# A change to a kernel

A Trainium2 kernel in raw Bass. Each change is traced through the code before it is run; then its result is given, and at the end why.

## The inputs

From the reference program:

~~~python
D_MODEL = 1024
BATCH = 1
SEQ = 256
DEPTH = 2
GRID_W = 64
CTX_LEN = 256
D_MIX = D_MODEL
HEAD_DIM = 64
CONV_CH = D_MIX // 4
CONV_K = 3
ATT_HEADS = D_MIX // 2 // HEAD_DIM
ATT_KV_HEADS = 2
ATT_GROUP = ATT_HEADS // ATT_KV_HEADS
WINDOW = 128
BLOCK = 128
GLA_HEADS = D_MIX // 4 // HEAD_DIM
GLA_DK = HEAD_DIM
GLA_DV = HEAD_DIM
GLA_RANK = 16
GLA_NORMALIZER = 16.0
GLA_CHUNK = 32
D_FF = ((8 * D_MODEL + 3 * 256 - 1) // (3 * 256)) * 256
N_MOD = 6
ROPE_BASE = 10000.0
EPS = 1e-6
COL_SIZES = (CONV_CH, CONV_CH, CONV_CH,
             ATT_HEADS * HEAD_DIM, ATT_KV_HEADS * HEAD_DIM, ATT_KV_HEADS * HEAD_DIM,
             GLA_HEADS * GLA_DK, GLA_HEADS * GLA_DK, GLA_HEADS * GLA_DV, GLA_HEADS * GLA_DV,
             2 * GLA_RANK)
N_IN = sum(COL_SIZES)
COL_SPLITS = tuple(int(v) for v in np.cumsum(COL_SIZES)[:-1])
N_MEM = 256
MLSTM_HEADS = 4
MLSTM_HEAD_DIM = D_MODEL // 16
MLSTM_WIDTH = MLSTM_HEADS * MLSTM_HEAD_DIM
MLSTM_CHUNK = 64
MLSTM_CONV = 4
def setup_inputs(seed=0):
    out = dict(first_inputs(seed))
    for name, value in second_inputs(seed + 1).items():
        if name != "x":
            out[name + "_2"] = value
    return out
def setup_inputs(seed=0):
    import zlib
    import numpy as np
    out = dict(_drawn_inputs(seed))
    spreads = {}
    factors = {'attn_sink': 3.886,
     'gla_norm_g': 3.989,
     'mlstm_b_i_2': 51.435,
     'conf_ln_b_2': 3.094,
     'norm_xattn_w_2': 3.54,
     'norm_final_w_2': 8.481,
     'mlstm_norm_w_2': 3.621}
    for name, (base, spread) in spreads.items():
        noise = np.random.default_rng([zlib.crc32(name.encode()), seed]).standard_normal(out[name].shape)
        drawn = base * np.exp(spread * noise) if base else spread * noise
        out[name] = __import__('jax').numpy.asarray(drawn.astype(out[name].dtype))
    for name, factor in factors.items():
        out[name] = (out[name] * factor).astype(out[name].dtype)
    return out
~~~

## The kernel

This version passes the check below. Parts that the changes do not touch are left out, as marked.

~~~python
from contextlib import ExitStack
import numpy as np
import concourse.bass as bass
from concourse import mybir
F32 = mybir.dt.float32
F32R = mybir.dt.float32r
U8 = mybir.dt.uint8
ALU = mybir.AluOpType
ACT = mybir.ActivationFunctionType
AX = mybir.AxisListType
P = 128
D = 1024
KT = D // P
T = 256
TT = T // P
EPS = 1e-6
DEPTH = 2
FF = 2816
FT = FF // P
HD = 64
N_EXP = 8
PIECE = 2048
SLOTS = 6
SPLITS = 3
AHEAD = 2
FFN_PIECES = FT + 2 * FT // 4
MOD_PIECES = 6 * D // 256
EARLY = 8
NEG = -1.0e30
# ... lines 30 to 33 left out
    at, n = {}, 0
    for layer in range(DEPTH):
# ... lines 36 to 38 left out
    for layer in range(DEPTH):
# ... lines 40 to 43 left out
        at[name, 0] = (n, n + width)
# ... lines 45 to 63 left out
    at = [n for n, kind in enumerate(kinds) if kind == "split"]
    return at[s] if s < len(at) else s - len(at) + len(kinds)
def build(nc, A, y_out):
    with ExitStack() as ctx:
        place = {"at": -(-nc.sbuf_base // 32) * 32}
        def sb(name, shape, dt=F32, over=None):
# ... lines 70 to 76 left out
        hT = sb("hT", [P, KT, 2 * T])
        h_lo = sb("h_lo", [P, KT, 2 * T], F32R, over="hT")
        mixT = sb("mixT", [P, KT, 2 * T])
        mix_lo = sb("mix_lo", [P, KT, 2 * T], F32R, over="mixT")
        a_hi = sb("a_hi", [P, KT, 2 * T], F32R)
        Z = sb("Z", [P, FT * 2 * T])
        Zr = sb("Zr", [P, FT * 2 * T], F32R, over="Z")
        tok = sb("tok", [P, 4 * 384])
# ... lines 85 to 96 left out
        sc = sb("sc", [P, 96])
# ... lines 98 to 100 left out
        bank = [psum[:, i, :] for i in range(8)]
        Zt = Z[:, :].rearrange("p (f n) -> p f n", n=2 * T)
        hflat = hT[:, :, :].rearrange("p a b -> p (a b)")
        mixflat = mixT[:, :, :].rearrange("p a b -> p (a b)")
        def const(name, lo=0, hi=None):
            a, b = CONST[name]
            return cst[:, a + lo:(b if hi is None else a + hi)]
        def v(name, layer=0, lo=0, hi=None):
            a, b = VEC[name, layer]
            return vec[:, a + lo:(b if hi is None else a + hi)]
        sems, seen = {}, {}
        def sem(name):
            if name not in sems:
                sems[name] = ctx.enter_context(nc.semaphore(name))
            return sems[name]
        def await_next(e, name, n=1):
            k = seen[e.engine, name] = seen.get((e.engine, name), 0) + n
            e.wait_ge(sem(name), k)
        def base(e, name):
            return seen.get((e.engine, name), 0)
        def advance(e, name, n):
            seen[e.engine, name] = base(e, name) + n
        def link(e, ins):
            name = f"own_{str(e.engine).split('.')[-1]}"
            ins.then_inc(sem(name), 1)
            await_next(e, name)
# ... lines 127 to 162 left out
        def mm(pe, *args, last_of=None, **kw):
            ins = pe.matmul(*args, **kw)
            if last_of:
                ins.then_inc(sem(last_of), 1)
            elif stream["release"]:
                ins.then_inc(sem("piece_used"), 1)
                stream["release"] = False
            return ins
# ... lines 171 to 254 left out
        def act_squares(act, n0, n1):
            for k in range(KT):
                act.activation(hT[:, k, n0:n1], xT[:, k, n0:n1], ACT.Square).then_inc(sem("squared"), 1)
        def act_norm(act, n0, n1, segments, split=True, squares=True):
# ... lines 259 to 263 left out
            act.activation(rs, rs, ACT.Exp, scale=-0.5).then_inc(sem("inverse_rms"), 1)
            for k in range(KT if split else 0):
# ... lines 266 to 271 left out
                act.activation(a_hi[:, k, n0:n1], hT[:, k, n0:n1], ACT.Copy).then_inc(sem("h_rounded"), 1)
# ... lines 273 to 289 left out
        def act_split_mix(act, kts, n):
            for k in range(kts):
                act.activation(a_hi[:, k, 0:n], mixT[:, k, 0:n], ACT.Copy).then_inc(sem("mix_rounded"), 1)
# ... lines 293 to 298 left out
        def hid(f, part, of=None):
            at = f * 2 * T + part * T
            return (Zr if of is None else of)[:, at:at + T]
        def pe_ffn(pe, run, off=0, first=False):
            for f in range(FT):
# ... lines 304 to 306 left out
                for half in range(2):
                    for k in range(KT):
                        if first and f == 0 and half == 0:
                            await_next(pe, "h_split")
                        for i, (wp, ap) in enumerate(THREE):
                            last = k == KT - 1 and i == 2
                            mm(pe, bank[2 * (f % 2) + half][:, 0:T],
                               w[wp][:, k * 256 + half * P:k * 256 + (half + 1) * P],
                               h(ap, k, off, off + T), start=k == 0 and i == 0, stop=last,
                               last_of="up" if last and half else None)
                stream["release"] = True
            for q in range(2 * FT):
# ... lines 319 to 323 left out
                for d in range(4):
                    if f == 0 and half == 1:
                        pe.wait_ge(sem("down_added"), run * 8 + d + 1)
                    for i, (wp, ap) in enumerate(THREE):
                        last = f == FT - 1 and i == 2
# ... lines 329 to 332 left out
        def act_ffn(act, run):
            for f in range(FT + 1):
# ... lines 335 to 341 left out
                if f >= 1:
                    act.wait_ge(sem("hidden_full"), run * FT + f)
                    act.activation(hid(f - 1, 0), hid(f - 1, 1, Z), ACT.Copy).then_inc(sem("hidden_rounded"), 1)
            for j in range(FT // 2):
                split_ahead(act, "act")
        def dve_ffn(dve, run, off, gains):
# ... lines 348 to 357 left out
            for j in range(FT // 2):
                split_ahead(dve, "dve")
                if j not in (FT // 4, FT // 2 - 1):
                    continue
                half = int(j > FT // 4)
                for q in range(4 * half, 4 * half + 4):
# ... lines 364 to 485 stand in the diff
        def act_log_sigmoid(act, t):
            await_next(act, "neg_abs")
            link(act, act.activation(t, t, ACT.Exp))
            act.activation(t, t, ACT.Ln, bias=1.0).then_inc(sem("log1p"), 1)
# ... lines 490 to 508 left out
        def pe_mod_piece(pe, m):
# ... lines 510 to 512 left out
            for k in range(KT):
                q = slice(k % 4 * 32, k % 4 * 32 + 32)
                mm(pe, bank[6 + m % 2][q, 0:256], c_mat[:, k, :], w[:, k * 256:(k + 1) * 256], start=k < 4, stop=k >= 4,
                   last_of="mod_sums" if k == KT - 1 else None)
            stream["release"] = True
        def act_mod_rows(act, m, first, rows_at):
            act.wait_ge(sem("mod_sums"), m + 1)
            act.activation(rows_at[:, m - first, :], bank[6 + m % 2][:, 0:256], ACT.Copy).then_inc(sem("mod_rows"), 1)
        def pe_mod_columns(pe, first, n, rows_at):
            pe.wait_ge(sem("mod_rows"), first + n)
            for m in range(first, first + n):
                for j in range(2):
                    mm(pe, bank[7][:, 256 + 4 * m + 2 * j:258 + 4 * m + 2 * j], rows_at[:, m - first, j * P:(j + 1) * P],
                       const("pair"), start=True, stop=True,
                       last_of="mod_columns" if m == first + n - 1 and j == 1 else None)
        def dve_mod_take(dve, first, n):
# ... lines 529 to 534 left out
            for i, name in ((0, "norm1"), (1, "norm2")):
                lo = 8 + 24 * i
# ... lines 537 to 571 left out
        def pe_mod_heads(pe, i):
            if i < len(IN_HEADS[0]):
                pe_mod_piece(pe, IN_HEADS[0][i])
            if i == len(IN_HEADS[0]) + 1:
                pe_mod_columns(pe, EARLY, IN_HEADS[0].stop - EARLY, rows_a)
        def act_mod_heads(act, i):
            if 0 < i <= len(IN_HEADS[0]):
                act_mod_rows(act, IN_HEADS[0][i - 1], EARLY, rows_a)
        def dve_mod_heads(dve, i):
            if i == len(IN_HEADS[0]) + 2:
                await_next(dve, "mod_columns")
                dve_mod_take(dve, EARLY, IN_HEADS[0].stop - EARLY)
# ... lines 584 to 591 left out
        def pe_rope(pe, layer):
            for j in range(5):
                if j >= 4:
                    await_next(pe, "rotated_read")
                mm(pe, bank[j % 4][:, 0:T], const("rot"), Zt[:, 6 + j, 0:T], start=True, stop=True,
                   last_of="rotated")
# ... lines 598 to 605 left out
        def dve_rope_conv(dve, layer):
            for j in range(5):
                await_next(dve, "rotated")
                z, t = Zt[:, 6 + j, 0:T], hT[:, j, 0:T]
                dve.tensor_tensor(t, bank[j % 4][:, 0:T], const("sin"), ALU.mult).then_inc(sem("rotated_read"), 1)
# ... lines 611 to 615 left out
            for c in range(2):
# ... lines 617 to 621 left out
                for j in (1, 2):
                    link(dve, dve.scalar_tensor_tensor(y, U[:, c, 0:ns, j:T + j], w(j), y, ALU.mult, ALU.add))
# ... lines 624 to 650 stand in the diff
        gE = [Z[:, (2 + i) * 1024:(3 + i) * 1024].rearrange("p (c n) -> p c n", c=2) for i in range(2)]
        gA = Z[:, 19 * 512 - 1024:19 * 512 + 1024].rearrange("p (t h n) -> p t h n", t=4, h=4)
        gK = Z[:, 4096:4352].rearrange("p (c n) -> p c n", c=2)
        gKt = Z[:, 4352:4608]
# ... lines 655 to 660 left out
        def pe_gla_gates(pe, layer):
            for t in range(4):
                for d in range(2):
                    ps = bank[t][:, d * 256:(d + 1) * 256]
                    mm(pe, ps, lr_ones[0:17, d, t * P:(t + 1) * P], gate_w[:, layer, d, :], start=True, stop=True,
                       last_of="gates" if d == 1 else None)
            for half in range(2):
                await_next(pe, "log_gates")
                for d in range(2):
                    for c in range(2):
                        for t in (2 * half, 2 * half + 1):
                            mm(pe, bank[4 + 2 * d + c][:, t * P:(t + 1) * P],
                               gG[:, t, d * 256 + c * P:d * 256 + (c + 1) * P],
                               const("tri" if d == 0 else "tri_r"), start=True, stop=True,
                               last_of="decays" if t == 3 else None)
# ... lines 676 to 686 left out
        def dve_gla_gates(dve, layer):
# ... lines 688 to 697 left out
            for g, t_abs in halves:
                await_next(dve, "log1p")
                dve.scalar_tensor_tensor(g, t_abs, -1.0 / 16, g, ALU.mult, ALU.add).then_inc(sem("log_gates"), 1)
# ... lines 701 to 744 left out
        def act_gla_levels(act, layer):
            n = 2 * T if layer == 0 else T
            for i, (l, d) in enumerate(gla_steps()):
                await_next(act, "level_decay")
                e = gE[i % 2][:, :, 0:n]
                act.activation(e, e, ACT.Exp).then_inc(sem("level_exp"), 1)
# ... lines 751 to 905 left out
        def act_gla_norm(act, layer):
# ... lines 907 to 912 left out
            for c in range(2):
                await_next(act, "gla_mean_square")
                link(act, act.activation(gR[:, c, 0:n], bank[4 + c][:, 0:n], ACT.Ln, bias=EPS))
                act.activation(gR[:, c, 0:n], gR[:, c, 0:n], ACT.Exp, scale=-0.5).then_inc(sem("gla_rms"), 1)
            for c in range(2):
                act.activation(gSi[:, c, 0:n], Zt[:, 15 + c, 0:n], ACT.Silu).then_inc(sem("gla_silu"), 1)
# ... lines 919 to 942 left out
        FC = sc[:, 76:84].rearrange("p (t c) -> p t c", t=2)
        BH = Z[:, 18 * 512:18 * 512 + 1536].rearrange("p (h n) -> p h n", h=4)
        FOX_B = [BH, Z[:, 0:1536].rearrange("p (h n) -> p h n", h=4)]
        def mv(t, h):
            return tok[:, t * 768 + h * HD:t * 768 + (h + 1) * HD]
        def fv(t, h):
            return tok[:, t * 768 + 256 + h * HD:t * 768 + 256 + (h + 1) * HD]
        def z2(i):
            return Zt[:, i, 0:T]
# ... lines 952 to 973 left out
        def dve_convs(dve, layer):
            spread = len(B2_WHO) - 4
            def step(g):
# ... lines 977 to 982 left out
                if g == 3:
                    dve.wait_ge(sem("product_out_dve"), base(dve, "product_in_dve"))
# ... lines 985 to 1011 left out
        def pe_b2_gates_ln(pe, layer):
            for c in range(2):
                mm(pe, bank[2][:, 0:T], const("mean"), z2(6 + c), start=c == 0, stop=c == 1,
                   last_of="ln_mean" if c == 1 else None)
# ... lines 1016 to 1019 left out
            for c in range(2):
                await_next(pe, "ln_squared")
                mm(pe, bank[3][:, 0:T], const("mean"), z2(8 + c), start=c == 0, stop=c == 1,
                   last_of="ln_var" if c == 1 else None)
            phase_end(pe)
        def act_b2_gates_ln(act, layer):
            act_log_sigmoid(act, sc[:, 0:24].rearrange("p (t c) -> p t c", t=2))
            for c in range(2):
                await_next(act, "ln_centred")
                act.activation(z2(8 + c), z2(6 + c), ACT.Square).then_inc(sem("ln_squared"), 1)
            await_next(act, "ln_var")
            link(act, act.activation(hT[:, 4, 0:T], bank[3][:, 0:T], ACT.Ln, bias=EPS, scale=4.0))
            act.activation(hT[:, 4, 0:T], hT[:, 4, 0:T], ACT.Exp, scale=-0.5).then_inc(sem("ln_rms"), 1)
# ... lines 1033 to 1039 left out
        def dve_b2_gates_ln(dve, layer):
            bias = v("gate_b", layer).unsqueeze(1).to_broadcast([P, 2, 16])
# ... lines 1042 to 1063 left out
        def dve_decay_columns(dve, B, f0, i0):
            for j in range(4):
# ... lines 1066 to 1069 left out
                if i0 is not None:
                    link(dve, ins)
                    i = [SG[:, t, i0 + j:i0 + j + 1] for t in range(2)]
                    dve.scalar_tensor_tensor(B[:, j, 0:P], const("ident"), i[0], B[:, j, 0:P], ALU.mult, ALU.add)
                    dve.scalar_tensor_tensor(B[:, j, 256:384], const("ident"), i[1], B[:, j, 256:384],
                                             ALU.mult, ALU.add)
        def decay_pairs(B, j, q):
            if q == 0:
                return [(const("tri"), B[:, j, 0:P], P)]
# ... lines 1079 to 1110 stand in the diff
                mm(pe, bank[c][:, 0:T], const("head_mean"), z2(8 + c), start=True, stop=True, last_of="m_mean_square")
            phase_end(pe)
        def act_m_norm(act, layer):
            for c in range(2):
                act.activation(z2(8 + c), z2(6 + c), ACT.Square).then_inc(sem("m_squared"), 1)
                act.activation(z2(4 + c), z2(4 + c), ACT.Sigmoid).then_inc(sem("m_gate"), 1)
            for c in range(2):
                await_next(act, "m_mean_square")
                link(act, act.activation(hT[:, 4 + c, 0:T], bank[c][:, 0:T], ACT.Ln, bias=EPS))
                act.activation(hT[:, 4 + c, 0:T], hT[:, 4 + c, 0:T], ACT.Exp, scale=-0.5).then_inc(sem("m_rms"), 1)
# ... lines 1121 to 1131 left out
        def x_groups(layer):
            g = []
            for j in range(2):
                g += feature_major([z2(2 * j), z2(2 * j + 1)], 0, T, float(P) ** -0.5)
            for j in range(2):
                g += feature_major([z2(4 + 2 * j), z2(5 + 2 * j)], T, 2 * T)
# ... lines 1138 to 1148 stand in the diff
        TOP = sc[:, 48:50].rearrange("p (t e) -> p t e", t=2)
        CMP = mixT[:, 0, 0:128].rearrange("p (t i j) -> p t i j", t=2, i=N_EXP)
        EQ = mixT[:, 1, 0:16].rearrange("p (t e) -> p t e", t=2)
        POS = sc[:, 52:72].rearrange("p (t e) -> p t e", t=2)
# ... lines 1153 to 1203 left out
        def act_router(act):
            await_next(act, "logits_below_max")
            act.activation(EX[:, :, :], EX[:, :, :], ACT.Exp).then_inc(sem("logits_exp"), 1)
            phase_end(act)
        def pe_router(pe):
# ... lines 1209 to 1216 left out
            for b, last in ((1, "tri"), (2, "ones")):
                mm(pe, bank[b][:, 0:N_EXP], const("ones"), RK[:, 0, :], start=True, stop=False)
                mm(pe, bank[b][:, 0:N_EXP], const(last), RK[:, 1, :], start=False, stop=True,
                   last_of="choice_counts" if b == 2 else None)
# ... lines 1221 to 1247 left out
        def act_gather(act, pre, r, i):
# ... lines 1249 to 1252 left out
            act.activation(place_w[i], bank[3][:, 0:T], ACT.Copy).then_inc(sem(pre + "_gates_placed"), 1)
# ... lines 1254 to 1311 left out
        def act_expert(act, pre, r, i, it):
# ... lines 1313 to 1326 left out
            for j in range(PAIRS):
                split_ahead(act, "act", it=it)
                if j == PAIRS // 2 + 1:
                    act.wait_ge(sem(pre + "_down"), r * 2 + 1)
                    act.activation(y_e[:, 0:512], bank[4], ACT.Copy).then_inc(sem(pre + "_y_copied"), 1)
                    act_gather(act, pre, r + 1, 1 - i)
            act.wait_ge(sem(pre + "_down"), r * 2 + 2)
            act.activation(y_e[:, 512:1024], bank[5], ACT.Copy).then_inc(sem(pre + "_y_copied"), 1)
# ... lines 1335 to 1410 left out
        def _(sp):
            sp.dma_start(c_in[:, :], A["c"]).then_inc(sem("c_in"), 16)
            sp.dma_start(cst[:, 0:N_FIRST], A["constants"][:, 0:N_FIRST]).then_inc(sem("consts_in"), 16)
            def load(n, s):
                src = A["stream"][n] if isinstance(n, int) else A["stream"][bass.ds(n, 1)].rearrange("o p c -> (o p) c")
                sp.dma_start(ring[:, s, :], src).then_inc(sem(f"piece_in_{s}"), 16)
            for n in range(2 * SLOTS):
# ... lines 1418 to 1425 left out
                if n == EARLY:
                    sp.dma_start(cst[:, N_FIRST:N_CONST], A["constants"][:, N_FIRST:N_CONST]).then_inc(sem("rest_in"), 16)
                    sp.dma_start(Z[:, 0:2 * LEVELS * P], A["level_masks"]).then_inc(sem("rest_in"), 16)
# ... lines 1429 to 1446 left out
            sp.dma_start(y_out, hT[:, :, 0:T]).then_inc(sem("y_stored"), 16)
            sp.wait_ge(sem("y_stored"), 16)
        @block.tensor
        def _(pe):
            for layer in range(DEPTH):
                n = 2 * T if layer == 0 else T
                if layer == 0:
                    pe_first(pe)
                else:
                    pe_norm(pe, 0, 2 * T)
# ... lines 1457 to 1463 stand in the diff
                pe_gla_out(pe, layer)
                pe_gla_norm(pe, layer)
                pe_products(pe, out_groups(KT, n, gate_gain(layer, 0), 2), "mix_split", "dve")
# ... lines 1467 to 1475 left out
            for layer in range(DEPTH):
                pe_norm(pe, 0, T)
# ... lines 1478 to 1494 stand in the diff
                pe_norm(pe, 0, T)
                if layer == 0:
# ... lines 1497 to 1510 left out
        def _(act):
            for layer in range(DEPTH):
                n = 2 * T if layer == 0 else T
                if layer == 0:
                    act_first(act)
                act_norm(act, 0, 2 * T, b1_segments(layer, 0, 2 * T), squares=layer > 0)
# ... lines 1517 to 1523 stand in the diff
                act_gla_out(act, layer)
                act_gla_norm(act, layer)
# ... lines 1526 to 1536 left out
            for layer in range(DEPTH):
                act_norm(act, 0, T, b2_seg("norm_mix", layer))
                act_outs[layer] = base(act, "product_in_act")
# ... lines 1540 to 1549 stand in the diff
                phase_end(act)
# ... lines 1551 to 1557 stand in the diff
                phase_end(act)
                act_norm(act, 0, T, b2_seg("norm_ffn", layer))
# ... lines 1560 to 1574 left out
        def _(dve):
            for layer in range(DEPTH):
# ... lines 1577 to 1580 left out
                if layer == 0:
                    dve.wait_ge(sem("rest_in"), 48)
                    link(dve, dve.tensor_copy(lvl_mask[:, :, :].rearrange("p l n -> p (l n)"), Z[:, 0:2 * LEVELS * P]))
                dve.memset(lr_ones, 1.0).then_inc(sem("masks_taken"), 1)
# ... lines 1585 to 1591 stand in the diff
                dve_gla_out(dve, layer)
                dve_gla_norm(dve, layer)
# ... lines 1594 to 1604 left out
            for k in range(KT):
                dve.tensor_copy(xT[:, k, 0:T], hT[:, k, 0:T])
            phase_end(dve)
            for layer in range(DEPTH):
                dve_norm(dve, 0, T, b2_seg("norm_mix", layer))
# ... lines 1610 to 1619 stand in the diff
                phase_end(dve)
# ... lines 1621 to 1627 stand in the diff
                phase_end(dve)
                dve_norm(dve, 0, T, b2_seg("norm_ffn", layer))
# ... lines 1630 to 1643 left out
                    phase_end(dve)
            dve_norm(dve, 0, T, [(0, T, (lambda k: v("final2", 0, k, k + 1)), None)], split=False)
# ... lines 1646 to 1651 stand in the diff
EXPERT_PHASES = 41
B1_PHASES = 18
def constants():
# ... lines 1655 to 1673 left out
    after = np.where(r[None, :] >= r[:, None], 0.0, NEG)
# ... lines 1675 to 1693 left out
def by_columns(w, width=256):
    k, n = w.shape
    return w.reshape(k // P, P, n // width, width).transpose(2, 1, 0, 3).reshape(-1, P, PIECE)
# ... lines 1697 to 1708 left out
def rows(x):
    x = np.asarray(x).reshape(1, -1)
    return np.broadcast_to(x, (P, x.shape[1]))
def kernel(**inputs):
# ... lines 1713 to 1715 left out
    pieces = []
    mods = np.concatenate([by_columns(i["w_mod"][l]) for l in range(DEPTH)], 0)
    heads = np.array([64 * h + k for t in range(4) for h in (t, t + 4) for k in range(64)])
    for l in range(DEPTH):
# ... lines 1720 to 1729 stand in the diff
        w = i["w_in_2"][l]
        w = np.concatenate([w[:, 1288:1544], w[:, 1032:1288], w[:, 0:512], w[:, 1024:1032], w[:, 3080:3088],
                            np.zeros((D, 240), np.float32), w[:, 512:1024], w[:, 1544:3080]], 1)
# ... lines 1733 to 1771 left out
    def turned(x):
# ... lines 1773 to 1777 left out
    A = {}
    for name, a in arrays.items():
        A[name] = nc.dram_tensor(f"in_{name}", a.shape, mybir.dt.from_np(a.dtype), kind="ExternalInput").ap()
# ... lines 1781 to 1785 left out
~~~

## The check

Each version is built for the chip and then run in the instruction-level simulator with its race detector on. The run must end, and the outputs must be finite and agree with the reference within bounds. A version can fail by a data race, a semaphore race, a deadlock, NaN or inf, wrong values, a read of memory that it has not written, or a refusal by the build. The simulator fills memory that was never written with NaN and refuses most reads of bytes that still belong to an earlier tile.

## Change 1, to the kernel above

~~~diff
--- before.py
+++ after.py
@@ -364,122 +364,153 @@
                     dve.wait_ge(sem("down"), run * 8 + q + 1)
                     ps, x = bank[4 + q % 4][:, 0:T], xT[:, q, off:off + T]
                     dve.scalar_tensor_tensor(x, ps, gains(q), x, ALU.mult, ALU.add).then_inc(sem("down_added"), 1)
-        BUF, TURN, MIX = 4, 2, 3
-        S = [hT[:, i, 0:512] for i in range(BUF)]
-        PT = [hT[:, BUF + i, 0:512] for i in range(2)]
-        def pe_attention(pe, units, between=lambda i: None):
-            n = len(units)
+        BUF, TURN, MIX = 3, 2, 3
+        def s_buf(pair, i, e):
+            w = 514 if pair["sinks"] else 258
+            return hflat[:, (2 * (i % BUF) + e) * w:(2 * (i % BUF) + e + 1) * w]
+        def pt_buf(pair, j, e):
+            at = (2 * (j % 2) + e) * 512
+            return Z[:, at:at + 512] if pair["sinks"] else hflat[:, 2048 + at // 2:2304 + at // 2]
+        def cols(i, of):
+            at = (i % BUF) * 12 + 2 * of
+            return sc[:, at:at + 2]
+        MAX, NEG_MAX, DEN, FLOOR, NEG_DEN, INV = range(6)
+        def pe_attention(pe, pairs, between=lambda i: None):
+            n = len(pairs)
             s_rd, p_rdy, pt_cp, o_cp = (base(pe, x) for x in ("scores_read", "probs", "probs_turned", "heads_out"))
             for i in range(n + MIX):
                 if i < n:
-                    u = units[i]
-                    if i >= 2:
-                        pe.wait_ge(sem("scores_read"), s_rd + i - 1)
-                    for j, (l, r, m) in enumerate(u["scores"]):
-                        last = j == len(u["scores"]) - 1
-                        mm(pe, bank[(6 if u["apart"] else 0) + i % 2][:, 0:m], l, r, start=j == 0, stop=last,
-                           last_of="scores" if last and not u["apart"] else None)
-                    if u["apart"]:
-                        l, r = u["apart"]
-                        mm(pe, bank[i % 2][:, 0:u["nk"]], l, r, start=True, stop=True, last_of="scores")
+                    p = pairs[i]
+                    if i >= 1:
+                        pe.wait_ge(sem("scores_read"), s_rd + 2 * i)
+                    for j in range(len(p["scores"][0])):
+                        for e in range(2):
+                            l, r, m = p["scores"][e][j]
+                            last = j == len(p["scores"][0]) - 1
+                            mm(pe, bank[(6 if p["apart"] else 0) + e][:, 0:m], l, r, start=j == 0, stop=last,
+                               last_of="scores" if last and not p["apart"] else None)
+                    for e in range(2 if p["apart"] else 0):
+                        l, r = p["apart"][e]
+                        mm(pe, bank[e][:, 0:p["nk"]], l, r, start=True, stop=True, last_of="scores")
                 if 0 <= i - TURN < n:
-                    u, j = units[i - TURN], i - TURN
-                    pe.wait_ge(sem("probs"), p_rdy + j + 1)
-                    if j >= 2:
-                        pe.wait_ge(sem("probs_turned"), pt_cp + j - 1)
-                    for b in range(u["nk"] // P):
-                        ins = pe.transpose(bank[2 + j % 2][:, b * P:(b + 1) * P],
-                                           S[j % BUF][:, b * P:(b + 1) * P], const("ident"))
-                    ins.then_inc(sem("turned"), 1)
+                    p, j = pairs[i - TURN], i - TURN
+                    if j >= 1:
+                        pe.wait_ge(sem("probs_turned"), pt_cp + 2 * j)
+                    for e in range(2):
+                        pe.wait_ge(sem("probs"), p_rdy + 2 * j + e + 1)
+                        for b in range(p["nk"] // P):
+                            ins = pe.transpose(bank[2 + e][:, b * P:(b + 1) * P],
+                                               s_buf(p, j, e)[:, b * P:(b + 1) * P], const("ident"))
+                        ins.then_inc(sem("turned"), 1)
                 if i >= MIX:
-                    u, j = units[i - MIX], i - MIX
-                    pe.wait_ge(sem("probs_turned"), pt_cp + j + 1)
+                    p, j = pairs[i - MIX], i - MIX
+                    pe.wait_ge(sem("probs_turned"), pt_cp + 2 * j + 2)
                     if j >= 2:
                         pe.wait_ge(sem("heads_out"), o_cp + j - 1)
-                    lo, hi = u["rows"]
-                    for b, vt in enumerate(u["v"]):
-                        last = b == len(u["v"]) - 1
-                        mm(pe, bank[4 + j % 2][lo:hi, 0:P], vt, PT[j % 2][:, b * P:(b + 1) * P],
-                           start=b == 0, stop=last, last_of="mixed" if last else None)
+                    nb = p["nk"] // P
+                    for b in range(nb):
+                        for e in range(2):
+                            rows_, at = p["place"][e]
+                            mm(pe, bank[4 + j % 2][rows_, at], p["v"][e][b], pt_buf(p, j, e)[:, b * P:(b + 1) * P],
+                               start=b == 0, stop=b == nb - 1, last_of="mixed" if b == nb - 1 and e else None)
                 between(i)
-            for x in ("scores_read", "probs", "probs_turned", "heads_out"):
-                advance(pe, x, n)
-        def act_attention(act, units, between=lambda i: None):
-            n = len(units)
-            nm, td, mx = (base(act, x) for x in ("neg_max", "turned", "mixed"))
+            advance(pe, "scores_read", 2 * n)
+            advance(pe, "probs", 2 * n)
+            advance(pe, "probs_turned", 2 * n)
+            advance(pe, "heads_out", n)
+        def act_attention(act, pairs, between=lambda i: None):
+            n = len(pairs)
+            nm, td, mx, sk = (base(act, x) for x in ("neg_max", "turned", "mixed", "sink_put"))
             for i in range(n + MIX):
                 if i < n:
-                    u = units[i]
-                    col = (i % BUF) * 8
+                    p = pairs[i]
                     act.wait_ge(sem("neg_max"), nm + i + 1)
-                    if u["apart"]:
-                        act.activation(sc[:, col + 3:col + 4], sc[:, col + 1:col + 2], ACT.Exp)
-                        act.activation(S[i % BUF][:, 0:u["nk"]], S[i % BUF][:, 0:u["nk"]], ACT.Exp,
-                                       bias=sc[:, col + 1:col + 2]).then_inc(sem("exps"), 1)
-                    else:
-                        if u["sink"] is not None:
-                            act.activation(sc[:, col + 3:col + 4], u["sink"], ACT.Exp, bias=sc[:, col + 1:col + 2])
-                        act.activation(S[i % BUF][:, 0:u["nk"]], S[i % BUF][:, 0:u["nk"]], ACT.Exp,
-                                       bias=sc[:, col + 1:col + 2], accum_out=sc[:, col + 2:col + 3])\
+                    if p["apart"]:
+                        act.activation(cols(i, FLOOR), cols(i, NEG_MAX), ACT.Exp)
+                    for e in range(2):
+                        neg = cols(i, NEG_MAX)[:, e:e + 1]
+                        if p["apart"]:
+                            s = s_buf(p, i, e)[:, 0:p["nk"]]
+                            act.activation(s, s, ACT.Exp, bias=neg).then_inc(sem("exps"), 1)
+                            continue
+                        if p["sinks"]:
+                            act.wait_ge(sem("sink_put"), sk + 2 * i + e + 1)
+                        s = s_buf(p, i, e)[:, 0:p["nk"] + (1 if p["sinks"] else 0)]
+                        act.activation(s, s, ACT.Exp, bias=neg, accum_out=cols(i, DEN)[:, e:e + 1])\
                            .then_inc(sem("exps"), 1)
                 if 0 <= i - TURN < n:
-                    u, j = units[i - TURN], i - TURN
-                    act.wait_ge(sem("turned"), td + j + 1)
+                    p, j = pairs[i - TURN], i - TURN
                     if j >= 2:
                         act.wait_ge(sem("mixed"), mx + j - 1)
-                    act.activation(PT[j % 2][:, 0:u["nk"]], bank[2 + j % 2][:, 0:u["nk"]], ACT.Copy)\
-                       .then_inc(sem("probs_turned"), 1)
+                    for e in range(2):
+                        act.wait_ge(sem("turned"), td + 2 * j + e + 1)
+                        act.activation(pt_buf(p, j, e)[:, 0:p["nk"]], bank[2 + e][:, 0:p["nk"]], ACT.Copy)\
+                           .then_inc(sem("probs_turned"), 1)
                 if i >= MIX:
-                    u, j = units[i - MIX], i - MIX
+                    p, j = pairs[i - MIX], i - MIX
                     act.wait_ge(sem("mixed"), mx + j + 1)
-                    lo, hi = u["rows"]
-                    act.activation(u["out"], bank[4 + j % 2][lo:hi, 0:P], ACT.Copy)\
+                    act.activation(p["out"], bank[4 + j % 2][:, 0:p["out"].shape[-1]], ACT.Copy)\
                        .then_inc(sem("heads_out"), 1)
                 between(i)
-            for x in ("neg_max", "turned", "mixed"):
-                advance(act, x, n)
-        def dve_attention(dve, units, between=lambda i: None):
-            n = len(units)
+            advance(act, "neg_max", n)
+            advance(act, "turned", 2 * n)
+            advance(act, "mixed", n)
+            if pairs[0]["sinks"]:
+                advance(act, "sink_put", 2 * n)
+        def dve_attention(dve, pairs, between=lambda i: None):
+            n = len(pairs)
             so, ex, td = (base(dve, x) for x in ("scores", "exps", "turned"))
             for i in range(n + 1):
                 if i < n:
-                    u = units[i]
-                    col = (i % BUF) * 8
-                    dve.wait_ge(sem("scores"), so + i + 1)
-                    if i >= BUF:
-                        dve.wait_ge(sem("turned"), td + i - BUF + 1)
-                    src = bank[6 + i % 2] if u["apart"] else bank[i % 2]
-                    ins = dve.tensor_tensor_reduce(S[i % BUF][:, 0:u["nk"]], src[:, 0:u["nk"]], u["mask"], 1.0,
-                                                   u["init"], ALU.add, ALU.max, sc[:, col:col + 1])
-                    if u["apart"]:
+                    p = pairs[i]
+                    for e in range(2):
+                        dve.wait_ge(sem("scores"), so + 2 * i + (2 if p["apart"] else e + 1))
+                        if i >= BUF:
+                            dve.wait_ge(sem("turned"), td + 2 * (i - BUF) + e + 1)
+                        src = bank[(6 if p["apart"] else 0) + e][:, 0:p["nk"]]
+                        ins = dve.tensor_tensor_reduce(s_buf(p, i, e)[:, 0:p["nk"]], src, p["mask"], 1.0, p["init"][e],
+                                                       ALU.add, ALU.max, cols(i, MAX)[:, e:e + 1])
+                        if not p["apart"]:
+                            ins.then_inc(sem("scores_read"), 1)
+                    if p["apart"]:
                         link(dve, ins)
                     else:
-                        ins.then_inc(sem("scores_read"), 1)
-                        await_next(dve, "scores_read")
-                    dve.tensor_scalar(sc[:, col + 1:col + 2], sc[:, col:col + 1], -1.0, None, ALU.mult)\
-                       .then_inc(sem("neg_max"), 1)
+                        await_next(dve, "scores_read", 2)
+                    dve.tensor_scalar(cols(i, NEG_MAX), cols(i, MAX), -1.0, None, ALU.mult).then_inc(sem("neg_max"), 1)
                 if i >= 1:
-                    u, j = units[i - 1], i - 1
-                    col = (j % BUF) * 8
-                    den = sc[:, col + 2:col + 3]
-                    Sj = S[j % BUF][:, 0:u["nk"]]
-                    dve.wait_ge(sem("exps"), ex + j + 1)
-                    if u["apart"]:
-                        ins = dve.tensor_tensor_reduce(Sj, bank[j % 2][:, 0:u["nk"]], Sj, HD ** -0.5, 0.0, ALU.mult,
-                                                       ALU.add, den)
-                        ins.then_inc(sem("scores_read"), 1)
-                        await_next(dve, "scores_read")
-                        link(dve, dve.tensor_scalar(sc[:, col + 4:col + 5], den, -1.0, None, ALU.mult))
-                        link(dve, dve.tensor_tensor(den, den, sc[:, col + 4:col + 5], ALU.max))
-                        link(dve, dve.tensor_tensor(den, den, sc[:, col + 3:col + 4], ALU.max))
-                    elif u["sink"] is not None:
-                        link(dve, dve.tensor_tensor(den, den, sc[:, col + 3:col + 4], ALU.add))
-                    link(dve, dve.reciprocal(sc[:, col + 5:col + 6], den))
-                    dve.tensor_scalar(Sj, Sj, sc[:, col + 5:col + 6], None, ALU.mult).then_inc(sem("probs"), 1)
+                    p, j = pairs[i - 1], i - 1
+                    den = cols(j, DEN)
+                    for e in range(2 if p["apart"] else 0):
+                        s = s_buf(p, j, e)[:, 0:p["nk"]]
+                        dve.wait_ge(sem("exps"), ex + 2 * j + e + 1)
+                        dve.tensor_tensor_reduce(s, bank[e][:, 0:p["nk"]], s, HD ** -0.5, 0.0, ALU.mult, ALU.add,
+                                                 den[:, e:e + 1]).then_inc(sem("scores_read"), 1)
+                    if p["apart"]:
+                        await_next(dve, "scores_read", 2)
+                        link(dve, dve.tensor_scalar(cols(j, NEG_DEN), den, -1.0, None, ALU.mult))
+                        link(dve, dve.tensor_tensor(den, den, cols(j, NEG_DEN), ALU.max))
+                        link(dve, dve.tensor_tensor(den, den, cols(j, FLOOR), ALU.max))
+                    dve.wait_ge(sem("exps"), ex + 2 * j + 2)
+                    link(dve, dve.reciprocal(cols(j, INV), den))
+                    for e in range(2):
+                        s = s_buf(p, j, e)[:, 0:p["nk"]]
+                        dve.tensor_scalar(s, s, cols(j, INV)[:, e:e + 1], None, ALU.mult).then_inc(sem("probs"), 1)
                 between(i)
             between(n + 1)
-            for x in ("scores", "exps", "turned"):
-                advance(dve, x, n)
+            advance(dve, "scores", 2 * n)
+            advance(dve, "exps", 2 * n)
+            advance(dve, "turned", 2 * n)
+        def pool_sinks(pool, pairs, after):
+            for other in ("pe", "act", "dve"):
+                pool.wait_ge(sem(f"phase_{other}"), after)
+            td = base(pool, "turned")
+            for i, p in enumerate(pairs):
+                for e in range(2):
+                    if i >= BUF:
+                        pool.wait_ge(sem("turned"), td + 2 * (i - BUF) + e + 1)
+                    pool.tensor_copy(s_buf(p, i, e)[:, p["nk"]:p["nk"] + 1], p["sinks"][e])\
+                        .then_inc(sem("sink_put"), 1)
+            advance(pool, "turned", 2 * len(pairs))
         def dve_log_sigmoid_a(dve, z, t):
             link(dve, dve.tensor_scalar(t, z, -1.0, None, ALU.mult))
             dve.tensor_tensor(t, t, z, ALU.min).then_inc(sem("neg_abs"), 1)
@@ -624,27 +655,26 @@
                 link(dve, dve.tensor_tensor(mixT[:, c, 0:ns * T].rearrange("p (s n) -> p s n", s=ns), y, seg(2),
                                             ALU.mult))
             phase_end(dve)
-        def b1_units(layer):
-            units = []
+        HALVES = (slice(0, HD), slice(HD, P))
+        def b1_pairs(layer):
+            pairs = []
             for s in range(2 if layer == 0 else 1):
-                for h in range(8):
-                    g, t = divmod(h, 4)
-                    r0 = g * HD
+                for t in range(4):
                     for q in range(TT):
-                        tq = s * T + q * P
+                        at = slice(s * T + q * P, s * T + (q + 1) * P)
                         keys = (0, 2 * T) if s == 0 else (T, 2 * T)
                         nk = keys[1] - keys[0]
                         if s == 0:
                             mask = const("masks", 0, 512) if q == 1 else const("masks", 384, 896)
                         else:
                             mask = const("masks", 128, 384)
-                        units.append(dict(apart=None,
-                            scores=[(Zt[r0:r0 + HD, 6 + t, tq:tq + P], Zt[r0:r0 + HD, 10, keys[0]:keys[1]], nk)],
-                            nk=nk, mask=mask, init=v("sink", layer, h, h + 1), sink=v("sink", layer, h, h + 1),
-                            v=[tok[:, b * 384 + g * HD:b * 384 + (g + 1) * HD] for b in range(keys[0] // P, keys[1] // P)],
-                            rows=((h % 2) * HD, (h % 2 + 1) * HD),
-                            out=mixT[(h % 2) * HD:(h % 2 + 1) * HD, 2 + h // 2, tq:tq + P]))
-            return units
+                        sinks = [v("sink", layer, h, h + 1) for h in (t, t + 4)]
+                        pairs.append(dict(apart=None, nk=nk, mask=mask, init=sinks, sinks=sinks,
+                            scores=[[(Zt[r, 6 + t, at], Zt[r, 10, keys[0]:keys[1]], nk)] for r in HALVES],
+                            v=[[tok[:, b * 384 + g * HD:b * 384 + (g + 1) * HD] for b in range(keys[0] // P, keys[1] // P)]
+                               for g in range(2)],
+                            place=[(r, slice(0, P)) for r in HALVES], out=mixT[:, 2 + t, at]))
+            return pairs
         gB = [hflat[:, d * 1024:(d + 1) * 1024].rearrange("p (c n) -> p c n", c=2) for d in range(2)]
         gG = hflat[:, 2048:4096].rearrange("p (t c) -> p t c", t=4)
         gM = [Z[:, i * 1024:(i + 1) * 1024].rearrange("p (c n) -> p c n", c=2) for i in range(2)]
@@ -1079,32 +1109,28 @@
             return [(const("tri"), B[:, j, P:384], 256), (const("ones"), B[:, j, 0:P], P)]
         def causal(q):
             return const("masks", 512, 640) if q == 0 else const("masks", 384, 640)
-        def fox_units():
-            units = []
-            for h in range(8):
-                part, j = divmod(h, 4)
-                r = slice((h % 2) * HD, (h % 2 + 1) * HD)
+        def fox_pairs():
+            pairs = []
+            for c in range(4):
                 for q in range(TT):
-                    nk = (q + 1) * P
-                    units.append(dict(apart=None,
-                        scores=[(Zt[r, 10 + h // 2, q * P:(q + 1) * P], Zt[r, 14 + h // 2, 0:nk], nk)]
-                               + decay_pairs(FOX_B[part], j, q),
-                        nk=nk, mask=causal(q), init=3 * NEG, sink=None,
-                        v=[fv(t, h) for t in range(q + 1)], rows=(r.start, r.stop),
-                        out=mixT[r, 4 + h // 2, q * P:(q + 1) * P]))
-            return units
-        def mlstm_units():
-            units = []
-            for h in range(4):
-                r = slice((h % 2) * HD, (h % 2 + 1) * HD)
+                    nk, at = (q + 1) * P, slice(q * P, (q + 1) * P)
+                    pairs.append(dict(apart=None, nk=nk, mask=causal(q), init=[3 * NEG] * 2, sinks=None,
+                        scores=[[(Zt[r, 10 + c, at], Zt[r, 14 + c, 0:nk], nk)]
+                                + decay_pairs(FOX_B[c // 2], 2 * (c % 2) + e, q) for e, r in enumerate(HALVES)],
+                        v=[[fv(t, 2 * c + e) for t in range(q + 1)] for e in range(2)],
+                        place=[(r, slice(0, P)) for r in HALVES], out=mixT[:, 4 + c, at]))
+            return pairs
+        def mlstm_pairs():
+            pairs = []
+            for c in range(2):
                 for q in range(TT):
-                    nk = (q + 1) * P
-                    units.append(dict(
-                        apart=(Zt[r, h // 2, q * P:(q + 1) * P], Zt[r, 2 + h // 2, 0:nk]),
-                        scores=decay_pairs(BH, h, q), nk=nk, mask=causal(q), init=FC[:, q, h:h + 1], sink=None,
-                        v=[mv(t, h) for t in range(q + 1)], rows=(r.start, r.stop),
-                        out=Zt[r, 6 + h // 2, q * P:(q + 1) * P]))
-            return units
+                    nk, at = (q + 1) * P, slice(q * P, (q + 1) * P)
+                    pairs.append(dict(nk=nk, mask=causal(q), init=[FC[:, q, 2 * c + e:2 * c + e + 1] for e in range(2)],
+                        sinks=None, apart=[(Zt[r, c, at], Zt[r, 2 + c, 0:nk]) for r in HALVES],
+                        scores=[decay_pairs(BH, 2 * c + e, q) for e in range(2)],
+                        v=[[mv(t, 2 * c + e) for t in range(q + 1)] for e in range(2)],
+                        place=[(r, slice(0, P)) for r in HALVES], out=Zt[:, 6 + c, at]))
+            return pairs
         def pe_m_norm(pe, layer):
             for c in range(2):
                 await_next(pe, "m_squared")
@@ -1138,11 +1164,12 @@
             for j in range(2):
                 g += token_major([tok[:, t * 768 + 256 * j:t * 768 + 256 * (j + 1)] for t in range(2)], 2)
             return g
-        def x_units():
-            return [dict(apart=None, scores=[(Zt[:, h, q * P:(q + 1) * P], z2(4 + h), T)], nk=T,
-                         mask=const("masks", 128, 384), init=3 * NEG, sink=None,
-                         v=[tok[:, t * 768 + h * P:t * 768 + (h + 1) * P] for t in range(2)], rows=(0, P),
-                         out=mixT[:, h, q * P:(q + 1) * P]) for h in range(4) for q in range(TT)]
+        def x_pairs():
+            return [dict(apart=None, nk=T, mask=const("masks", 128, 384), init=[3 * NEG] * 2, sinks=None,
+                         scores=[[(Zt[:, h, q * P:(q + 1) * P], z2(4 + h), T)] for q in range(TT)],
+                         v=[[tok[:, t * 768 + h * P:t * 768 + (h + 1) * P] for t in range(2)]] * 2,
+                         place=[(slice(0, P), slice(q * P, (q + 1) * P)) for q in range(TT)],
+                         out=mixT[:, h, 0:T]) for h in range(4)]
         LG = sc[:, 0:16].rearrange("p (t e) -> p t e", t=2)
         RK = sc[:, 16:32].rearrange("p (t e) -> p t e", t=2)
         EX = sc[:, 32:48].rearrange("p (t e) -> p t e", t=2)
@@ -1457,7 +1484,7 @@
                 pe_products(pe, b1_groups(layer), "h_split")
                 phase_end(pe)
                 pe_rope(pe, layer)
-                pe_attention(pe, b1_units(layer), (lambda i: pe_mod_heads(pe, i)) if layer == 0 else lambda i: None)
+                pe_attention(pe, b1_pairs(layer), (lambda i: pe_mod_heads(pe, i)) if layer == 0 else lambda i: None)
                 phase_end(pe)
                 pe_gla_gates(pe, layer)
                 pe_gla_levels(pe, layer)
@@ -1478,17 +1505,17 @@
                 pe_products(pe, b2_groups(layer), "h_split", B2_WHO)
                 phase_end(pe)
                 pe_b2_gates_ln(pe, layer)
-                pe_attention(pe, mlstm_units())
+                pe_attention(pe, mlstm_pairs())
                 phase_end(pe)
                 pe_m_norm(pe, layer)
-                pe_attention(pe, fox_units())
+                pe_attention(pe, fox_pairs())
                 phase_end(pe)
                 pe_products(pe, out_groups(KT, T, one, 2), "mix_split", "dve")
                 phase_end(pe)
                 pe_norm(pe, 0, 2 * T)
                 pe_products(pe, x_groups(layer), "h_split")
                 phase_end(pe)
-                pe_attention(pe, x_units())
+                pe_attention(pe, x_pairs())
                 phase_end(pe)
                 pe_products(pe, out_groups(4, T, one, 4), "mix_split", "dve")
                 phase_end(pe)
@@ -1517,7 +1544,7 @@
                 take_products(act, "act", b1_groups(layer), upto=FIRST_SPLITS[layer])
                 phase_end(act)
                 act_rope(act, layer)
-                act_attention(act, b1_units(layer), (lambda i: act_mod_heads(act, i)) if layer == 0 else lambda i: None)
+                act_attention(act, b1_pairs(layer), (lambda i: act_mod_heads(act, i)) if layer == 0 else lambda i: None)
                 phase_end(act)
                 act_gla_gates(act, layer)
                 act_gla_levels(act, layer)
@@ -1540,10 +1567,10 @@
                 take_products(act, "act", b2_groups(layer), B2_WHO)
                 phase_end(act)
                 act_b2_gates_ln(act, layer)
-                act_attention(act, mlstm_units())
+                act_attention(act, mlstm_pairs())
                 phase_end(act)
                 act_m_norm(act, layer)
-                act_attention(act, fox_units())
+                act_attention(act, fox_pairs())
                 phase_end(act)
                 act_split_mix(act, KT, T)
                 take_products(act, "act", out_groups(KT, T, one, 2), "dve")
@@ -1551,7 +1578,7 @@
                 act_norm(act, 0, 2 * T, mem_seg(layer))
                 take_products(act, "act", x_groups(layer))
                 phase_end(act)
-                act_attention(act, x_units())
+                act_attention(act, x_pairs())
                 phase_end(act)
                 act_split_mix(act, 4, T)
                 take_products(act, "act", out_groups(4, T, one, 4), "dve")
@@ -1585,7 +1612,7 @@
                 take_products(dve, "dve", b1_groups(layer), upto=FIRST_SPLITS[layer])
                 phase_end(dve)
                 dve_rope_conv(dve, layer)
-                dve_attention(dve, b1_units(layer), (lambda i: dve_mod_heads(dve, i)) if layer == 0 else lambda i: None)
+                dve_attention(dve, b1_pairs(layer), (lambda i: dve_mod_heads(dve, i)) if layer == 0 else lambda i: None)
                 phase_end(dve)
                 dve_gla_gates(dve, layer)
                 dve_gla_levels(dve, layer)
@@ -1610,10 +1637,10 @@
                 take_products(dve, "dve", b2_groups(layer), B2_WHO, dve_convs(dve, layer))
                 phase_end(dve)
                 dve_b2_gates_ln(dve, layer)
-                dve_attention(dve, mlstm_units())
+                dve_attention(dve, mlstm_pairs())
                 phase_end(dve)
                 dve_m_norm(dve, layer)
-                dve_attention(dve, fox_units())
+                dve_attention(dve, fox_pairs())
                 phase_end(dve)
                 dve_split_mix(dve, KT, T)
                 take_products(dve, "dve", out_groups(KT, T, one, 2), "dve")
@@ -1621,7 +1648,7 @@
                 dve_norm(dve, 0, 2 * T, mem_seg(layer))
                 take_products(dve, "dve", x_groups(layer))
                 phase_end(dve)
-                dve_attention(dve, x_units())
+                dve_attention(dve, x_pairs())
                 phase_end(dve)
                 dve_split_mix(dve, 4, T)
                 take_products(dve, "dve", out_groups(4, T, one, 4), "dve")
@@ -1646,6 +1673,8 @@
             dve.drain().then_inc(sem("y_ready"), 1)
         @block.gpsimd
         def _(pool):
+            for layer in range(DEPTH):
+                pool_sinks(pool, b1_pairs(layer), layer * B1_PHASES // DEPTH + 2)
             for other in ("pe", "act", "dve"):
                 pool.wait_ge(sem(f"phase_{other}"), B1_PHASES)
             pool.dma_start(xT[:, :, T:2 * T], A["memT"]).then_inc(sem("mem_in"), 16)
@@ -1720,10 +1749,12 @@
         w = i["w_in"][l]
         none = np.zeros((D, 112), np.float32)
         w = np.concatenate([w[:, 0:768], w[:, 768:1280][:, heads], w[:, 1280:2576], none, w[:, 2576:2592], none], 1)
+        out = i["w_out"][l]
+        out = np.concatenate([out[0:256], out[256:768][heads], out[768:]], 0)
         if l == 0:
-            pieces += [mods[0:EARLY], by_columns(w), mods[EARLY:EARLY + MOD_PIECES], by_columns(i["w_out"][l])]
+            pieces += [mods[0:EARLY], by_columns(w), mods[EARLY:EARLY + MOD_PIECES], by_columns(out)]
         else:
-            pieces += [by_columns(w), mods[EARLY + MOD_PIECES:], by_columns(i["w_out"][l])]
+            pieces += [by_columns(w), mods[EARLY + MOD_PIECES:], by_columns(out)]
         for _ in range(2 if l == 0 else 1):
             pieces += ffn_pieces(i["w_up"][l][:, 0:FF], i["w_up"][l][:, FF:2 * FF], i["w_down"][l])
     for l in range(DEPTH):
~~~

### Trace

1. The diff, hunk by hunk.
- Attention core: units become pairs. `BUF` goes 4 to 3, `s_buf` cuts `hflat` at width 514 or 258, and `pt_buf` lies in `Z[0:2048]` or `hflat[2048:3072]`. `cols` takes `sc[0:36]`. Score banks are 0/1 (6/7 for decays), turn banks 2/3, mix banks 4/5. Semaphores: `scores`, `scores_read`, `exps`, `probs`, `turned`, `probs_turned`, `mixed`, `heads_out`, `neg_max`, and the new `sink_put`.
- `pool_sinks`: GpSimd copies a sink value into column `nk` of each score buffer.
- `b1_pairs`, `fox_pairs`, `mlstm_pairs`, `x_pairs`: new descriptions, each with a `place` per half.
- Call sites on the three engines are renamed. The pool block calls `pool_sinks` with `layer * 9 + 2`.
- Host: the attention rows of `w_out` are reordered by `heads`.

2. Space in `hflat` (8 × 512 = 4096 floats). With sinks: 6 × 514 = 3084, and `PT` goes to `Z`. Without: 6 × 258 = 1548, and `PT` starts at 2048 and ends at 2048 + 4 × 256 = 3072. Nothing overlaps.

3. `PT` in `Z[0:2048]` covers `Zt` tiles 0 to 3, the region where the first 512 projection columns would sit. Does a conv read meet the ACT write? ACT first writes there after `turned`, which needs `probs` from DVE, and DVE enters attention only after `dve_rope_conv` and its `phase_end(dve)`. The chain orders it. Where `rows_a` lies is left out.

4. B1 counts, layer 0, n = 16 (2 × 4 × 2), not apart.
- i = 0: PE issues e = 0 and e = 1, so `scores` is +2. DVE waits +1 and +2, and each reduce increments `scores_read`, +2. `await_next(dve, "scores_read", 2)` closes the same-engine read of MAX, and `neg_max` is +1.
- i = 1: PE waits `s_rd + 2`, already reached by DVE's pair 0 reads. DVE then reads pair 1, normalizes pair 0 after `exps` +2, and gives `probs` +2.
- i = 2: PE scores pair 2 after `scores_read` 4, then transposes pair 0 after `probs` 1 and 2.
- i = 7: scores wait 14, `probs_turned` wait is 2 × 5 = 10, and the mix of pair 4 waits `probs_turned` 10 and `heads_out` 3. All are made by earlier trips.
- i = 18: the mix of pair 15 waits `probs_turned` 32, the total. B1 runs through.

5. Sinks. Does the pool write column `nk` while the older pair still holds the slot? For i = 3, e = 0 the wait is `td + 1`, the transpose of pair 0, e = 0. That transpose follows `probs`, which follows `exps`, so the ACT read of column 512 is over too. For s = 1, nk = 256, column 256 lies inside the older 512-wide data, and the same wait covers it. The exponent reads `nk + 1` columns after `sink_put` 2i + e + 1. The operands are SBUF, legal for GpSimd. Whether phase 2 is the end of rope on all three engines hangs on `phase_end` lines left out of `pe_rope` and `act_rope`; DVE's second phase is printed at the end of `dve_rope_conv`. Layer 1 asks for phase 11, consistent with 9 phases per layer.

6. B1 output order: tile 2 + t holds head t in rows 0:64 and t + 4 in rows 64:128. `heads` lists (t, t + 4) per t, and `out[256:768][heads]` matches.

7. The mix: `for b` is outer, `for e` inner, `start=b == 0` for both halves in one bank. In B1, mlstm and fox the halves are rows 0:64 and 64:128, different quadrants. The Trainium skill's PSUM page says a starting matmul clears written bits over its whole bank times the quadrants it writes, so these groups stay independent.

8. `x_pairs` has `place` rows 0:128 for both, columns 0:128 and 128:256, nb = 2. Order: (b0, e0) start, (b0, e1) start, (b1, e0), (b1, e1). The second start clears e0's bits in the same bank and quadrants. Then (b1, e0) overwrites instead of adding, so the first key block is lost for q = 0. On a chip that gives finite, wrong values in cross attention, on every schedule that gets there.

9. Now the apart case, `mlstm_pairs`, n = 4. Question: who makes the `scores_read` that PE waits for at i = 1?
- PE, i = 0: decay sums into banks 6 and 7 with `last_of` None, then the two apart matmuls into banks 0 and 1, `scores` +2.
- DVE, i = 0: waits `so + 2`, reduces from banks 6 and 7. `if not p["apart"]: ins.then_inc(sem("scores_read"), 1)` is skipped; `link` instead; `neg_max` +1. `scores_read` stays +0. `i >= 1` is false.
- ACT, i = 0: exponentials, `exps` +2. That touches no `scores_read`.
- PE, i = 1: `if i >= 1: pe.wait_ge(sem("scores_read"), s_rd + 2 * i)` asks for +2 before any matmul of pair 1.
- DVE, i = 1: `if i < n` comes first, with `dve.wait_ge(sem("scores"), so + 2 * i + 2)`, that is so + 4. Only pair 1's apart matmuls raise `scores` past so + 2.
- The increments of `scores_read` for pair 0 sit in DVE's `if i >= 1:` block, after that wait in the same program.

10. So PE waits for DVE's second stage of pair 0, and DVE waits for PE's scores of pair 1 before reaching it. Could another line lift either count? In the printed code `scores_read` is incremented only in `dve_attention`, and `scores` only by the two `last_of="scores"` sites in `pe_attention`. The removed code waited `s_rd + i - 1` from i = 2 on alternating banks, which left one unit of slack; the pair form uses both banks at once and removes it. An off-by-one base does not rescue it: `advance(pe, "scores_read", 2 * n)` after B1 matches the 2n increments made there, and DVE's `await_next` advances its own count by 2 per pair.

11. Fox and cross attention are not apart, so they follow the B1 pattern and have no such cycle, but fox comes after mlstm in the program.

12. `cols` reaches `sc[34:36]` for INV of slot 2. What else lives there in the second block is partly left out; FC at 76 is clear of it.

13. Ranking. The cycle of step 9 is certain on every schedule, in the first layer of the second block, at pair 1 of mlstm. The wrong cross-attention accumulation of step 8 lies later and is not reached. The forecast is a deadlock between PE on `scores_read` and DVE on `scores`.

Verdict before the run: it deadlocks (chance of passing: 2 in 100).

### Result

The version deadlocked.

~~~text
DeadlockException: Deadlock detected!
simulate(): machine quiescent with 64 timeline(s) still parked — deadlock:
  core 0 I-21422: parked on SemWait { wait: SyncWait { sync_type: semaphore, id: 202, ant_name: Some("neg_max"), wait_mode: sem_ge_imm, wait_value: Some(26), wait_reg: None }, receive_overhead_ns: 8 }
  core 0 I-26616: parked on SemWait { wait: SyncWait { sync_type: semaphore, id: 132, ant_name: Some("scores"), wait_mode: sem_ge_imm, wait_value: Some(52), wait_reg: None }, receive_overhead_ns: 7 }
[cut]
~~~

## Trying a fix

Steps 9 and 10 found it. B1 consumes 24 pairs, so `neg_max` 26 and `scores` 52 belong to `mlstm_pairs` pair 1; the cut message does not show PE's wait. DVE must normalize an apart pair before reading the next. Step 8's interleaved starts are mended too.

~~~diff
--- before.py
+++ after.py
@@ -409,9 +409,11 @@
                         pe.wait_ge(sem("heads_out"), o_cp + j - 1)
                     nb = p["nk"] // P
-                    for b in range(nb):
-                        for e in range(2):
-                            rows_, at = p["place"][e]
-                            mm(pe, bank[4 + j % 2][rows_, at], p["v"][e][b], pt_buf(p, j, e)[:, b * P:(b + 1) * P],
-                               start=b == 0, stop=b == nb - 1, last_of="mixed" if b == nb - 1 and e else None)
+                    order = [(b, e) for b in range(nb) for e in range(2)]
+                    if p["place"][0][0] == p["place"][1][0]:
+                        order = [(b, e) for e in range(2) for b in range(nb)]
+                    for b, e in order:
+                        rows_, at = p["place"][e]
+                        mm(pe, bank[4 + j % 2][rows_, at], p["v"][e][b], pt_buf(p, j, e)[:, b * P:(b + 1) * P],
+                           start=b == 0, stop=b == nb - 1, last_of="mixed" if b == nb - 1 and e else None)
                 between(i)
             advance(pe, "scores_read", 2 * n)
@@ -461,5 +463,6 @@
             n = len(pairs)
             so, ex, td = (base(dve, x) for x in ("scores", "exps", "turned"))
-            for i in range(n + 1):
+            lag = 0 if pairs[0]["apart"] else 1
+            for i in range(n + lag):
                 if i < n:
                     p = pairs[i]
@@ -478,6 +481,6 @@
                         await_next(dve, "scores_read", 2)
                     dve.tensor_scalar(cols(i, NEG_MAX), cols(i, MAX), -1.0, None, ALU.mult).then_inc(sem("neg_max"), 1)
-                if i >= 1:
-                    p, j = pairs[i - 1], i - 1
+                if i >= lag:
+                    p, j = pairs[i - lag], i - lag
                     den = cols(j, DEN)
                     for e in range(2 if p["apart"] else 0):
~~~

With `lag` 0, DVE gives pair 0's two `scores_read` increments after `exps`, before it asks for pair 1's `scores`; totals per pair stay the same. In cross attention each query group ends before the next start clears bits. The remaining risk is hidden: `cols` now reaches `sc[35]`, S ends at `hflat` 3084, and `between` in B1 reaches only 17 on DVE, so left-out `SG`, `rows_a` or `IN_HEADS` could still spoil values. Passing is more likely than not. Chance of passing: 72 in 100.

The patched version passed the check.

The run confirms that the two mends together suffice in the simulator; the patched version was not run on a chip. `lag` 0 cures the cycle. The sentence "DVE must normalize an apart pair before reading the next" is too strong: PE could also issue the next pair's decay sums before it waits for banks 0 and 1, with separate semaphores for filling and for freeing banks 6 and 7. A separate semaphore alone, with PE's wait left before the decay matmuls, would keep the cycle. The patch gives up DVE's reduction of the next mLSTM pair during ACT's exponentials. No run tested the reordered mix alone, and the run isolates neither hunk.

## Why change 1 failed

The code decides it: a wait must not ask for something that the other engine makes only after an increment placed later in the waiter's own program. The change set this up by using both banks in every pair. Before, `bank[i % 2]` and PE's first wait at i = 2 left one unit of slack. A chip would hang too, since the cycle is in the semaphore counts.

The trace in hindsight. The forecast of a deadlock was right. Step 9 decided it, and step 10 closed the ways out.

The message settles that B1 attention completed in both layers without a hang, as step 4 held. Steps 3, 5 and 12 rest partly on left-out lines (`phase_end`, `rows_a`, other uses of `sc`); the failing run bears on them only up to its stop, while the patched version passed the whole check.

Step 8's second fault, two `start` matmuls in one bank on the same rows in `x_pairs`, was not reached in the failing version. The patched version does not have it: `order` finishes one half before the other starts where both halves have the same rows. Since no run had only the first fault mended, the second fault itself was not seen.

To carry over. When a change leaves fewer free buffers between two engines, as when one trip uses both banks that used to alternate between trips, recheck each wait for the freed bank: if the consumer frees it only after waiting for the next trip's output, the two engines form a cycle.
